# Constant set-up on GpSimd and its hand-over to the TensorEngine for the decay cumulative sum

A Trainium2 kernel in raw Bass, reviewed for correctness before it was run.

## The reference

~~~python
import jax, jax.numpy as jnp
from jax import lax
import numpy as np
D_MODEL = 2048
BATCH = 1
SEQ = 512
DEPTH = 1
D_MIX = D_MODEL
ATTN_WIDTH = D_MIX // 2
LRU_WIDTH = D_MIX - ATTN_WIDTH
ATTN_HEAD_DIM = 128
ATTN_HEADS = ATTN_WIDTH // ATTN_HEAD_DIM
LRU_BLOCKS = 8
LRU_BLOCK_W = LRU_WIDTH // LRU_BLOCKS
CONV_W = 4
LRU_C = 8.0
Q_BLOCK = 128
NORM_EPS = 1e-6
N_IN = 3 * ATTN_WIDTH + ATTN_HEADS + ATTN_WIDTH + LRU_WIDTH + LRU_WIDTH
SPLITS = (ATTN_WIDTH, 2 * ATTN_WIDTH, 3 * ATTN_WIDTH, 3 * ATTN_WIDTH + ATTN_HEADS,
          4 * ATTN_WIDTH + ATTN_HEADS, 4 * ATTN_WIDTH + ATTN_HEADS + LRU_WIDTH)
kernel_name = "hymba_fox_rglru_parallel_heads"
def _rmsnorm(x, g):
    x32 = x.astype(jnp.float32)
    y = x32 * lax.rsqrt(jnp.mean(x32 * x32, axis=-1, keepdims=True) + NORM_EPS)
    return (y * g.astype(jnp.float32)).astype(x.dtype)
def _forgetting_attention(q, k, v, log_f):
    B, S, H, Dh = q.shape
    qh = q.transpose(0, 2, 1, 3)
    kh = k.transpose(0, 2, 1, 3)
    vh = v.transpose(0, 2, 1, 3)
    c = jnp.cumsum(log_f, axis=1).transpose(0, 2, 1)
    kpos = jnp.arange(S)
    scale = ATTN_HEAD_DIM ** -0.5
    n_blocks = S // Q_BLOCK
    def block(i):
        start = i * Q_BLOCK
        qb = lax.dynamic_slice_in_dim(qh, start, Q_BLOCK, axis=2)
        cq = lax.dynamic_slice_in_dim(c, start, Q_BLOCK, axis=2)
        s = jnp.einsum('bhqd,bhkd->bhqk', qb, kh,
                       preferred_element_type=jnp.float32) * scale
        s = s + cq[..., :, None] - c[..., None, :]
        qpos = start + jnp.arange(Q_BLOCK)
        s = jnp.where(kpos[None, :] <= qpos[:, None], s, -jnp.inf)
        p = jax.nn.softmax(s, axis=-1)
        return jnp.einsum('bhqk,bhkd->bhqd', p.astype(vh.dtype), vh)
    out = lax.map(block, jnp.arange(n_blocks))
    return out.transpose(1, 0, 3, 2, 4).reshape(B, S, H * Dh)
def _causal_depthwise_conv(x, w, b):
    y = lax.conv_general_dilated(
        x, w[:, None, :].astype(x.dtype), window_strides=(1,),
        padding=[(CONV_W - 1, 0)], dimension_numbers=('NWC', 'WIO', 'NWC'),
        feature_group_count=x.shape[-1])
    return y + b.astype(x.dtype)
def _rg_lru(x, w_r, b_r, w_i, b_i, lam):
    B, S, C = x.shape
    xb = x.reshape(B, S, LRU_BLOCKS, LRU_BLOCK_W)
    r = jax.nn.sigmoid((jnp.einsum('bsnc,ncd->bsnd', xb, w_r).reshape(B, S, C) + b_r).astype(jnp.float32))
    i = jax.nn.sigmoid((jnp.einsum('bsnc,ncd->bsnd', xb, w_i).reshape(B, S, C) + b_i).astype(jnp.float32))
    log_a = -LRU_C * r * jax.nn.softplus(-lam.astype(jnp.float32))
    a = jnp.exp(log_a)
    mult = jnp.sqrt(-jnp.expm1(2.0 * log_a))
    u = mult * i * x.astype(jnp.float32)
    def combine(left, right):
        a1, b1 = left
        a2, b2 = right
        return a1 * a2, a2 * b1 + b2
    _, h = lax.associative_scan(combine, (a, u), axis=1)
    return h.astype(x.dtype)
def setup_inputs(seed: int = 0) -> dict:
    key = jax.random.key(seed)
    ks = jax.random.split(key, 16)
    f32 = jnp.float32
    x = jax.random.normal(ks[0], (BATCH, SEQ, D_MODEL), f32)
    norm_g = 1.0 + 0.01 * jax.random.normal(ks[1], (DEPTH, D_MODEL), f32)
    w_in = jax.random.normal(ks[2], (DEPTH, D_MODEL, N_IN), f32) * D_MODEL ** -0.5
    b_f = 2.0 + 0.5 * jax.random.normal(ks[3], (DEPTH, ATTN_HEADS), f32)
    conv_w = jax.random.normal(ks[4], (DEPTH, CONV_W, LRU_WIDTH), f32) * CONV_W ** -0.5
    conv_b = 0.01 * jax.random.normal(ks[5], (DEPTH, LRU_WIDTH), f32)
    w_rg = jax.random.normal(ks[6], (DEPTH, LRU_BLOCKS, LRU_BLOCK_W, LRU_BLOCK_W), f32) * LRU_BLOCK_W ** -0.5
    b_rg = 0.01 * jax.random.normal(ks[7], (DEPTH, LRU_WIDTH), f32)
    w_ig = jax.random.normal(ks[8], (DEPTH, LRU_BLOCKS, LRU_BLOCK_W, LRU_BLOCK_W), f32) * LRU_BLOCK_W ** -0.5
    b_ig = 0.01 * jax.random.normal(ks[9], (DEPTH, LRU_WIDTH), f32)
    a0 = jax.random.uniform(ks[10], (DEPTH, LRU_WIDTH), f32, minval=0.9, maxval=0.999)
    lru_lambda = jnp.log(a0) - jnp.log1p(-a0)
    attn_norm_g = 1.0 + 0.01 * jax.random.normal(ks[11], (DEPTH, ATTN_WIDTH), f32)
    lru_norm_g = 1.0 + 0.01 * jax.random.normal(ks[12], (DEPTH, LRU_WIDTH), f32)
    w_out = jax.random.normal(ks[13], (DEPTH, D_MIX, D_MODEL), f32) * D_MIX ** -0.5
    final_norm_g = 1.0 + 0.01 * jax.random.normal(ks[14], (D_MODEL,), f32)
    return {"x": x, "norm_g": norm_g, "w_in": w_in, "b_f": b_f, "conv_w": conv_w,
            "conv_b": conv_b, "w_rg": w_rg, "b_rg": b_rg, "w_ig": w_ig, "b_ig": b_ig,
            "lru_lambda": lru_lambda, "attn_norm_g": attn_norm_g, "lru_norm_g": lru_norm_g,
            "w_out": w_out, "final_norm_g": final_norm_g}
def reference(x, norm_g, w_in, b_f, conv_w, conv_b, w_rg, b_rg, w_ig, b_ig,
              lru_lambda, attn_norm_g, lru_norm_g, w_out, final_norm_g):
    B, S, _ = x.shape
    for l in range(DEPTH):
        h = _rmsnorm(x, norm_g[l])
        proj = jnp.einsum('bsd,dn->bsn', h, w_in[l])
        q, k, v, f_logit, z_attn, x_lru, z_lru = jnp.split(proj, SPLITS, axis=-1)
        log_f = jax.nn.log_sigmoid((f_logit + b_f[l]).astype(jnp.float32))
        attn = _forgetting_attention(q.reshape(B, S, ATTN_HEADS, ATTN_HEAD_DIM),
                                     k.reshape(B, S, ATTN_HEADS, ATTN_HEAD_DIM),
                                     v.reshape(B, S, ATTN_HEADS, ATTN_HEAD_DIM), log_f)
        attn = _rmsnorm(attn, attn_norm_g[l]) * jax.nn.silu(z_attn)
        u = _causal_depthwise_conv(x_lru, conv_w[l], conv_b[l])
        lru = _rg_lru(u, w_rg[l], b_rg[l], w_ig[l], b_ig[l], lru_lambda[l])
        lru = _rmsnorm(lru, lru_norm_g[l]) * jax.nn.silu(z_lru)
        mixed = jnp.concatenate([attn, lru], axis=-1)
        x = x + jnp.einsum('bsm,md->bsd', mixed, w_out[l])
    return _rmsnorm(x, final_norm_g)
_drawn_inputs = setup_inputs
def setup_inputs(seed=0):
    import zlib
    import numpy as np
    out = dict(_drawn_inputs(seed))
    spreads = {}
    factors = {'norm_g': 6.482,
     'conv_b': 16.832,
     'b_rg': 60.085,
     'b_ig': 54.901,
     'attn_norm_g': 64.0,
     'lru_norm_g': 64.0,
     'final_norm_g': 31.045}
    for name, (base, spread) in spreads.items():
        noise = np.random.default_rng([zlib.crc32(name.encode()), seed]).standard_normal(out[name].shape)
        drawn = base * np.exp(spread * noise) if base else spread * noise
        out[name] = __import__('jax').numpy.asarray(drawn.astype(out[name].dtype))
    for name, factor in factors.items():
        out[name] = (out[name] * factor).astype(out[name].dtype)
    return out
~~~

## The kernel before

This version passed the check below.

Parts that the change does not touch are left out, as marked.

~~~python
import concourse.bass as bass
from concourse import mybir
from contextlib import ExitStack
F32 = mybir.dt.float32
F32R = mybir.dt.float32r
ALU = mybir.AluOpType
ACT = mybir.ActivationFunctionType
AX_X = mybir.AxisListType.X
ds = bass.ds
P = 128
S = 512
TT = S // P
D = 2048
KC = D // P
W = D // 2
NH = W // P
EPS = 1e-6
SCALE = float(P) ** -0.5
LRU_C = 8.0
MASKED = -3.0e38
COL_Q, COL_K, COL_V = 0, W, 2 * W
COL_ZA = 3 * W + NH
COL_X = 4 * W + NH
COL_ZL = 5 * W + NH
RING = 4
CREDIT = RING
UCOLS = 1024
AHEAD = 3
VF = W + NH
A_GROUPS = 3
A_COLS = VF // A_GROUPS
A_FIRST = COL_V + (A_GROUPS - 1) * A_COLS
A_UNITS = 8
ROUNDS = 4
SLABS = 5
B_COLS = 2 * P
B_UNITS = 4
SLOTS = SLABS * B_UNITS
QUARTERS = 4
C_COLS = D // QUARTERS
C_UNITS = 8
FIRST, MIDDLE, LAST = slice(0, 704), slice(704, D - C_COLS), slice(D - C_COLS, D)
N_A = A_GROUPS * A_UNITS
N_B = ROUNDS * SLOTS
N_C = QUARTERS * C_UNITS
B0 = N_A
C0 = N_A + N_B
TRI = [0, 128, 384, 768]
TRI_COLS = 1280
PT_AT = [0, 512, 1024, 896]
ATANH = [1.0 / 15, 1.0 / 13, 1.0 / 11, 1.0 / 9, 1.0 / 7, 1.0 / 5, 1.0 / 3]
V_CONVB, V_BR, V_BI, V_LAM, V_GA, V_GL, V_CONVW = range(7)
N_VEC = 10
def hybrid_layer(nc, x, norm_g, w_in, b_f, conv_w, conv_b, w_rg, b_rg, w_ig, b_ig, lru_lambda,
# ... lines 55 to 59 left out
    with ExitStack() as ctx:
# ... lines 61 to 73 left out
        def sem(name):
            return ctx.enter_context(nc.semaphore(name))
# ... lines 76 to 100 left out
        at_pT = region(8 * TRI_COLS)
        pT_hi = sb("pT_hi", [P, TRI_COLS], at_pT, F32R)
        pT_lo = sb("pT_lo", [P, TRI_COLS], at_pT + 4 * TRI_COLS, F32R)
        first_hi = sb("first_hi", [P, 2, S], at_pT, F32R)
        first_lo = sb("first_lo", [P, 2, S], at_pT + 4 * TRI_COLS, F32R)
        at_vh = region(4 * TT * P)
        vh_hi = sb("vh_hi", [P, TT, P], at_vh, F32R)
        vh_lo = own("vh_lo", [P, TT, P], F32R)
        gate_w = own("gate_w", [P, 4, P])
        neg_c = own("neg_c", [NH, S])
        at_neg_c = region(8 * S)
        neg_c_head = sb("neg_c_head", [P, 2, S], at_neg_c)
        gate_hi = sb("gate_hi", [P, 4, P], at_neg_c, F32R)
        gate_lo = sb("gate_lo", [P, 4, P], at_neg_c + 16 * P, F32R)
        neg_c_dram = nc.dram_tensor("neg_c_dram", (NH, S), F32, kind="Internal").ap()
        squares = own("squares", [P, 2, S])
        sum_sq = own("sum_sq", [P, 2, S])
        at_z = region(8 * S)
        z_sig = sb("z_sig", [P, 2, S], at_z)
        u_hi = sb("u_hi", [P, 2, S], at_kq + 12288, F32R)
        u_lo = sb("u_lo", [P, 2, S], at_z, F32R)
        ident = own("ident", [P, P])
        param = own("param", [P, N_VEC * NH])
        param_row = sb("param_row", [N_VEC * NH, P], at_probs + 4 * D)
        upper = sb("upper", [P, P], at_probs + 2 * 4 * TRI_COLS - 4 * P)
        ones = sb("ones", [P, P], at_vh)
        ones_row = sb("ones_row", [1, P], at_v + 4 * D, F32R)
        gain_row = sb("gain_row", [1, D], at_v)
        gain_hi = sb("gain_hi", [1, D], at_kq + 4 * D, F32R)
        gain_lo = sb("gain_lo", [1, D], at_pT, F32R)
        ms_x0 = own("ms_x0", [P, 1])
        ones_col = own("ones_col", [P, 1])
        bf_all = own("bf_all", [P, NH])
        SPC = TT * NH + NH
        sp_in, sp_e, sp_s, sp_s2, sp_q = (
            sb(name, [P, SPC], at_probs + 4 * D + 4 * P + 4 * SPC * i)
            for i, name in enumerate(("sp_in", "sp_e", "sp_s", "sp_s2", "sp_q")))
        softp = own("softp", [P, SPC])
        s8 = own("s8", [P, NH])
        neg_s8 = own("neg_s8", [P, NH])
        ms_x = own("ms_x", [P, TT])
        rstd_x = own("rstd_x", [P, TT])
        cq = own("cq", [P, TT, NH])
        row_max = own("row_max", [P, 2, TT])
        row_sum = own("row_sum", [P, 2, TT])
        row_inv = own("row_inv", [P, 2, TT])
        rstd_g = own("rstd_g", [P, 2 * TT])
        ms_y = own("ms_y", [P, TT, QUARTERS])
        rstd_y = own("rstd_y", [P, TT])
        ms_first = own("ms_first", [P, TT])
        bank = ctx.enter_context(nc.psum_tensor("bank", [P, 8, S], F32))
        x_loaded = [sem(f"x_loaded{t}") for t in range(TT)]
        x_half_loaded = sem("x_half_loaded")
        x_half_squared = sem("x_half_squared")
        table_loaded = sem("table_loaded")
        gain_loaded = sem("gain_loaded")
        gain_hi_ready = sem("gain_hi_ready")
        gain_lo_ready = sem("gain_lo_ready")
        gain_spread = sem("gain_spread")
        gain_ready_act = sem("gain_ready_act")
        gain_ready_dve = sem("gain_ready_dve")
        params_loaded = sem("params_loaded")
        raw_loaded = [sem(f"raw_loaded{s}") for s in range(RING)]
        gate_w_loaded = sem("gate_w_loaded")
        y_loaded = sem("y_loaded")
        gout_loaded = sem("gout_loaded")
        stored = sem("stored")
        consts_ready = sem("consts_ready")
        ident_zero = sem("ident_zero")
        x_squared = sem("x_squared")
        x_var = sem("x_var")
        x_std = sem("x_std")
        xn_ready = sem("xn_ready")
        x_turned = sem("x_turned")
        h_hi_ready = sem("h_hi_ready")
        h_lo_ready = sem("h_lo_ready")
        params_turned = sem("params_turned")
        hi_ready = sem("hi_ready")
        lo_ready = sem("lo_ready")
        unit_used = sem("unit_used")
        v_done = sem("v_done")
        v_copied_act = sem("v_copied_act")
        v_copied_dve = sem("v_copied_dve")
        sp_neg = sem("sp_neg")
        sp_exp = sem("sp_exp")
        sp_ready = sem("sp_ready")
        sp_turned = sem("sp_turned")
        kq_hi_ready = sem("kq_hi_ready")
        kq_ready = sem("kq_ready")
        neg_c_ready = sem("neg_c_ready")
        neg_c_stored = sem("neg_c_stored")
        neg_c_loaded = [sem("neg_c_loaded0"), sem("neg_c_loaded1")]
        scores_done = sem("scores_done")
        c_summed = sem("c_summed")
        cq_copied = sem("cq_copied")
        score_read = sem("score_read")
        biased = sem("biased")
        masked = sem("masked")
        row_maxed = sem("row_maxed")
        max_ready = sem("max_ready")
        exp_done = sem("exp_done")
        inv_ready = sem("inv_ready")
        probs_ready = sem("probs_ready")
        probs_turned = sem("probs_turned")
        pT_hi_ready = sem("pT_hi_ready")
        pT_ready = sem("pT_ready")
        vh_hi_ready = sem("vh_hi_ready")
        vh_ready = sem("vh_ready")
        pv_done = sem("pv_done")
        pv_read = sem("pv_read")
        squared = sem("squared")
        sq_added = sem("sq_added")
        u_begun = sem("u_begun")
        taps = sem("taps")
        u_ready = sem("u_ready")
        u_hi_ready = sem("u_hi_ready")
        u_split = sem("u_split")
        gate_hi_ready = sem("gate_hi_ready")
        gate_ready = sem("gate_ready")
        gates_done = sem("gates_done")
        gates_read = sem("gates_read")
        iu_ready = sem("iu_ready")
        zl_sig = sem("zl_sig")
        zl_read = sem("zl_read")
        act_lru = sem("act_lru")
        decay_ready = sem("decay_ready")
        mult_sq = sem("mult_sq")
        mult_ready = sem("mult_ready")
        drive_ready = sem("drive_ready")
        h_ready = sem("h_ready")
        h_squared = sem("h_squared")
        lru_done = sem("lru_done")
        za_sig = sem("za_sig")
        za_read = sem("za_read")
        mixA_done = sem("mixA_done")
        mix_hi_ready = sem("mix_hi_ready")
        mix_ready = sem("mix_ready")
# ... lines 238 to 254 left out
        KIND_A, KIND_B, KIND_C = (2, A_COLS), (KC // B_UNITS, B_COLS), (2, C_COLS)
# ... lines 256 to 307 left out
        def _(pe):
# ... lines 309 to 311 left out
                return nc.tensor.matmul(dst, a_lo, b_hi, start=False, stop=stop)
            pe.sem_inc(gates_done, 1)
            def turn_x(t):
                for b in range(4):
                    pe.wait_ge(xn_ready, 2 * t + b // 2 + 1)
                    if t >= 1:
                        pe.wait_ge(h_lo_ready, 4 * (t - 1) + b + 1)
                    for j in range(4):
                        k = 4 * b + j
                        mm = nc.tensor.transpose(bank[:, 4 + b, j * P:(j + 1) * P],
                                                 x_in[:, t, k * P:(k + 1) * P], ident[:])
                    mm.then_inc(x_turned, 1)
            def wide(dst, k, t, s, kk, kind, start, stop):
                if kind is KIND_C and k < 2:
                    hi, lo = first_hi[:, k], first_lo[:, k]
                else:
                    hi, lo = hT_hi[:, k], hT_lo[:, k]
                tok = slice(t * P, (t + 1) * P)
                return three(dst, hi[:, tok], lo[:, tok], slot(w_hi, s, kind)[:, kk, :],
                             slot(w_lo, s, kind)[:, kk, :], start, stop)
            pe.wait_ge(consts_ready, 1)
            for b in range(4):
                cols = slice(b * S, (b + 1) * S)
                pe.wait_ge(gain_hi_ready, b + 1)
                nc.tensor.matmul(bank[:, b, :], ones_row[:, :], gain_hi[:, cols], start=True, stop=False)
                pe.wait_ge(gain_lo_ready, b + 1)
                nc.tensor.matmul(bank[:, b, :], ones_row[:, :], gain_lo[:, cols], start=False, stop=True
                                 ).then_inc(gain_spread, 1)
            turn_x(0)
            turn_x(1)
            for half in range(2):
                for t in range(TT):
                    if half == 0:
                        pe.wait_ge(gain_ready_act, 2)
                        pe.wait_ge(gain_ready_dve, 2)
                    for u in range(4 * half, 4 * half + 4):
                        pe.wait_ge(lo_ready, u + 1 + CREDIT)
                        pe.wait_ge(h_lo_ready, 4 * t + u // 2 + 1)
                        for kk in range(2):
                            k = 2 * u + kk
                            mm = wide(bank[:, t, 0:A_COLS], k, t, u % RING, kk, KIND_A, k == 0, k == KC - 1)
                            if k == KC - 1 and t < TT - 1:
                                mm.then_inc(v_done, 1)
                        if t == TT - 1:
                            mm.then_inc(unit_used, 1)
                    if half == 0 and t < TT - 2:
                        turn_x(t + 2)
                    if half == 0 and t == TT - 1:
                        pe.wait_ge(params_loaded, 16 * 8)
                        nc.tensor.transpose(bank[:, 4, 0:N_VEC * NH], param_row[:, :],
                                            ident[0:N_VEC * NH, 0:N_VEC * NH]).then_inc(params_turned, 1)
            with pe.Fori(1, A_GROUPS) as g:
                for u in range(A_UNITS):
                    pe.wait_ge(lo_ready, g * A_UNITS + (u + 1 + CREDIT))
                    for kk in range(2):
                        k = 2 * u + kk
                        for t in range(TT):
                            if k == 0:
                                pe.wait_ge((v_copied_act, v_copied_dve)[t % 2], g * 2 + (t // 2 - 1))
                            mm = wide(bank[:, t, 0:A_COLS], k, t, u % RING, kk, KIND_A, k == 0, k == KC - 1)
                            if k == KC - 1 and t < TT - 1:
                                mm.then_inc(v_done, 1)
                    mm.then_inc(unit_used, 1)
            pe.wait_ge(sp_ready, 1)
            for t in range(TT):
                mm = nc.tensor.transpose(bank[0:NH, 7, t * P:(t + 1) * P], softp[:, t * NH:(t + 1) * NH],
                                         ident[:])
            mm.then_inc(sp_turned, 1)
            nc.tensor.matmul(bank[:, 6, 0:TT * NH], upper[:, :], softp[:, 0:TT * NH], start=True, stop=False)
            for back in range(1, TT):
                mm = nc.tensor.matmul(bank[:, 6, back * NH:TT * NH], ones[:, :],
                                      softp[:, 0:(TT - back) * NH], start=False, stop=back == TT - 1)
            mm.then_inc(c_summed, 1)
            pe.wait_ge(v_copied_act, 2 * A_GROUPS)
            pe.wait_ge(v_copied_dve, 2 * A_GROUPS)
            def unit(g, u, b0):
                pe.wait_ge(lo_ready, g * SLOTS + (B0 + u + 1 + CREDIT))
                hi, lo = slot(w_hi, u % RING, KIND_B), slot(w_lo, u % RING, KIND_B)
                for kk in range(4):
                    k = (u % B_UNITS) * 4 + kk
                    for c in range(2):
                        ch = slice(c * P, (c + 1) * P)
                        mm = three(bank[:, b0 + c, :], hi[:, kk, ch], lo[:, kk, ch], hT_hi[:, k, :],
                                   hT_lo[:, k, :], k == 0, k == KC - 1)
                mm.then_inc(unit_used, 1)
            def scores(g, c):
                if c == 0:
                    pe.wait_ge(za_read, g * 2 + 1)
                    pe.wait_ge(neg_c_ready, 1)
                    pe.wait_ge(cq_copied, 1)
                pe.wait_ge(kq_ready, g * 4 + (3 + c))
                for i in range(TT):
                    if c == 1:
                        pe.wait_ge(score_read, g * 8 + (i + 1))
                    rows, keys = slice(i * P, (i + 1) * P), slice(0, (i + 1) * P)
                    mm = three(bank[:, 4 + i, keys], q_hi[:, c, rows], q_lo[:, c, rows], k_hi[:, c, keys],
                               k_lo[:, c, keys], True, True)
                    mm.then_inc(scores_done, 1)
            def turn_probs(g, c):
                pe.wait_ge(probs_ready, g * 2 + (c + 1))
                if c == 0:
                    pe.wait_ge(score_read, g * 8 + 8)
                else:
                    pe.wait_ge(pT_ready, g * 6 + 3)
                for b, tiles in ((4, (0,)), (5, (1, 3)), (6, (2,))):
                    for j in tiles:
                        for i in range(j, TT):
                            at = PT_AT[j] - 512 * (b - 4) + (i - j) * P
                            mm = nc.tensor.transpose(bank[:, b, at:at + P],
                                                     probs[:, c, TRI[i] + j * P:TRI[i] + (j + 1) * P],
                                                     ident[:])
                    mm.then_inc(probs_turned, 1)
            def values(g, c):
                pe.wait_ge(pT_ready, g * 6 + 3 * (c + 1))
                pe.wait_ge(vh_ready, g * 2 + (c + 1))
                if c == 1:
                    pe.wait_ge(pv_read, g * 2 + 1)
                for j in range(TT):
                    cols = slice(PT_AT[j], PT_AT[j] + S - j * P)
                    mm = three(bank[:, 7, j * P:S], vh_hi[:, j, :], vh_lo[:, j, :], pT_hi[:, cols],
                               pT_lo[:, cols], j == 0, j == TT - 1)
                mm.then_inc(pv_done, 1)
            def gates(g, c):
                if c == 0:
                    pe.wait_ge(gate_ready, g + 1)
                    pe.wait_ge(u_split, g * 2 + 2)
                else:
                    pe.wait_ge(gates_read, g * 2 + 1)
                for gate in range(2):
                    mm = three(bank[:, gate, :], gate_hi[:, 2 * gate + c, :], gate_lo[:, 2 * gate + c, :],
                               u_hi[:, c, :], u_lo[:, c, :], True, True)
                mm.then_inc(gates_done, 1)
            with pe.Fori(0, ROUNDS) as g:
                for u in range(SLOTS):
                    if u in (9, 10):
                        scores(g, u - 9)
                    if u in (11, 13):
                        turn_probs(g, (u - 11) // 2)
                    if u in (12, 14):
                        values(g, (u - 12) // 2)
                    if u in (14, 15):
                        gates(g, u - 14)
                    if u == 18:
                        pe.wait_ge(gates_read, g * 2 + 2)
                    if u == 19:
                        pe.wait_ge(zl_read, g * 2 + 2)
                        pe.wait_ge(pv_read, g * 2 + 2)
                    unit(g, u, (0, 2, 0, 2, 4)[u // B_UNITS])
            pe.wait_ge(sq_added, 4 * ROUNDS)
            for i in range(2 * TT):
                mm = nc.tensor.matmul(bank[:, 6, i:i + 1], sum_sq[:, i // TT, (i % TT) * P:(i % TT + 1) * P],
                                      ones_col[:, :], start=True, stop=True)
            mm.then_inc(ssq_done, 1)
            def project(q, units, tiles):
                for u in units:
                    pe.wait_ge(lo_ready, q * C_UNITS + (C0 + u + 1 + CREDIT))
                    pe.wait_ge(mix_ready, 2 * u + 2)
                    half = u // (C_UNITS // 2)
                    for kk in range(2):
                        k = 2 * u + kk
                        first, last = k % NH == 0, k % NH == NH - 1
                        for t in tiles:
                            if first:
                                if half == 1 and t == 0:
                                    pe.wait_ge(za_read, 2 * ROUNDS + 1)
                                    pe.wait_ge(g_var, 1)
                                pe.wait_ge(y_read, q * 8 + (4 * half + t + 1))
                            mm = wide(bank[:, 4 * half + t, :], k, t, u % RING, kk, KIND_C, first, last)
                            if last and t < TT - 1:
                                mm.then_inc(y_done, 1)
                    if TT - 1 in tiles:
                        mm.then_inc(unit_used, 1)
            with pe.Fori(0, QUARTERS - 1) as q:
                project(q, range(C_UNITS), range(TT))
            project(QUARTERS - 1, range(C_UNITS // 2), range(TT))
            for t in range(TT):
                project(QUARTERS - 1, range(C_UNITS // 2, C_UNITS), (t,))
        @block.scalar
        def _(act):
            def activate(dst, src, f, **kw):
                return nc.scalar.activation(dst, src, f, **kw)
            def split_hi(n, s, cols, loads):
                act.wait_ge(raw_loaded[s], loads * 16)
                act.wait_ge(unit_used, n + 1)
                activate(w_hi[:, s, 0:cols], raw[:, s, 0:cols], ACT.Copy).then_inc(hi_ready, 1)
            act.sem_inc(unit_used, RING)
            act.dma_start(gain_row[:], norm_g).then_inc(gain_loaded, 16)
            act.wait_ge(ident_zero, 2)
            activate(rstd_x[:, 0:1], ones[:, 0:1], ACT.Sqrt).then_inc(table_loaded, 1)
            activate(ones_row[:], ones[0:1, :], ACT.Copy)
            act.wait_ge(table_loaded, 1)
            act.wait_ge(gain_loaded, 16)
            for b in range(4):
                cols = slice(b * S, (b + 1) * S)
                activate(gain_hi[:, cols], gain_row[:, cols], ACT.Copy).then_inc(gain_hi_ready, 1)
            def square_x(t):
                if t == 0:
                    act.wait_ge(x_half_loaded, 16)
                    activate(junk[:, 0:D // 2], x_in[:, 0, 0:D // 2], ACT.Square, accum_out=ms_x0[:]
                             ).then_inc(x_half_squared, 1)
                    act.wait_ge(x_loaded[t], 16)
                    activate(junk[:, D // 2:D], x_in[:, 0, D // 2:D], ACT.Square, accum_out=ms_x[:, 0:1]
                             ).then_inc(x_squared, 1)
                    return
                act.wait_ge(x_loaded[t], 16)
                act.wait_ge(x_half_squared, 1)
                act.wait_ge(x_squared, t)
                activate(junk[:], x_in[:, t, :], ACT.Square, accum_out=ms_x[:, t:t + 1]
                         ).then_inc(x_squared, 1)
            def std_x(t):
                act.wait_ge(x_var, t + 1)
                activate(rstd_x[:, t:t + 1], rstd_x[:, t:t + 1], ACT.Sqrt).then_inc(x_std, 1)
            def h_hi(t):
                for b in range(4):
                    act.wait_ge(x_turned, 4 * t + b + 1)
                    activate(hT_hi[:, 4 * b:4 * b + 4, t * P:(t + 1) * P],
                             bank[:, 4 + b, :].rearrange("p (k n) -> p k n", k=4), ACT.Copy).then_inc(h_hi_ready, 1)
            for t in range(TT):
                square_x(t)
                std_x(t)
                if t < 2:
                    split_hi(2 * t, 2 * t, 2 * A_COLS, 1)
                if t == 0:
                    for b in (2, 3):
                        act.wait_ge(gain_spread, b + 1)
                        activate(gain_in[:, b * S:(b + 1) * S], bank[:, b, :], ACT.Copy).then_inc(gain_ready_act, 1)
                if t >= 1:
                    h_hi(t - 1)
                if t < 2:
                    split_hi(2 * t + 1, 2 * t + 1, 2 * A_COLS, 1)
            h_hi(TT - 1)
            def split_ahead(n):
                split_hi(n, n % RING, 2 * A_COLS if n < N_A else UCOLS, n // RING + 1)
            def copy_v(g):
                col = (A_GROUPS - 1 - g) * A_COLS
                for t in (0, 2):
                    act.wait_ge(v_done, 3 * g + t + 1)
                    activate(v_raw[:, t, col:col + A_COLS], bank[:, t, 0:A_COLS], ACT.Copy
                             ).then_inc(v_copied_act, 1)
            for g in range(A_GROUPS):
                for u in range(A_UNITS):
                    n = g * A_UNITS + u + AHEAD
                    if g == 0 and u == A_UNITS - 1:
                        copy_v(g)
                    if n >= RING:
                        split_ahead(n)
                    if g == 1 and u == 0:
                        act.wait_ge(sp_neg, 1)
                        activate(sp_e[:], sp_e[:], ACT.Exp).then_inc(sp_exp, 1)
                if g > 0:
                    copy_v(g)
            def split_round(g, u):
                n = B0 + u + AHEAD
                split_hi(g * SLOTS + n, n % RING, UCOLS, g * SLABS + (n // RING + 1))
            def to_hi(g, dst, b0, slot_end):
                act.wait_ge(unit_used, g * SLOTS + (B0 + slot_end + RING))
# ... lines 568 to 659 left out
                    if u == 17:
                        for c in range(2):
                            act.wait_ge(mult_sq, g * 2 + (c + 1))
                            activate(r_gate[:, c, :], r_gate[:, c, :], ACT.Sqrt).then_inc(mult_ready, 1)
                    if u == 18:
                        for c in range(2):
                            act.wait_ge(h_ready, g * 2 + (c + 1))
                            act.wait_ge(sq_added, g * 4 + (c + 1))
                            activate(squares[:, c:c + 1, :], mix[:, ds(g * 2 + (NH + c), 1), :],
                                     ACT.Square).then_inc(squared, 1)
                        with act.If_eq(act.to_reg(g), ROUNDS - 1):
                            for k in range(2):
                                activate(first_hi[:, k, :], mix[:, k, :], ACT.Copy).then_inc(mix_hi_ready, 1)
                    if u == 19:
                        act.wait_ge(lru_done, g * 2 + 2)
                        act.wait_ge(sq_added, g * 4 + 4)
                        act.wait_ge(unit_used, g * SLOTS + (B0 + 20 + RING))
                        for c in range(2):
                            activate(z_sig[:, c, :], bank[:, 4 + c, :], ACT.Sigmoid).then_inc(za_sig, 1)
            def mix_hi(k):
                if k == NH - 2:
                    act.wait_ge(mixA_done, 2 * ROUNDS)
                activate(hT_hi[:, k, :], mix[:, k, :], ACT.Copy).then_inc(mix_hi_ready, 1)
            act.wait_ge(unit_used, C0 + RING)
            for u in range(C_UNITS):
                if u == 0:
                    mix_hi(2)
                    mix_hi(3)
                split_ahead(C0 + u + AHEAD)
                if 1 <= u < 4:
                    for k in range(4 * u, 4 * u + 4):
                        mix_hi(k)
                if u == 1:
                    act.wait_ge(g_var, 1)
                    activate(rstd_g[:], rstd_g[:], ACT.Sqrt).then_inc(g_std, 1)
                if u == 4:
                    act.wait_ge(mix_ready, KC)
                    act.dma_start(y[:], x[0].rearrange("(t p) d -> p t d", p=P)).then_inc(y_loaded, 16)
                    act.dma_start(gain_out[:], final_norm_g.partition_broadcast(P)).then_inc(gout_loaded, 16)
            def square_y(q, after=None):
                for t in range(TT):
                    act.wait_ge(y_read, q * 8 + (8 + 4 + t + 1))
                    activate(junk[:, t * C_COLS:(t + 1) * C_COLS], y[:, t, ds(q * C_COLS, C_COLS)], ACT.Square,
                             accum_out=ms_y[:, t, ds(q, 1)]).then_inc(y_squared, 1)
                    if after:
                        after(t)
                act.wait_ge(y_squared, q * TT + TT)
            with act.Fori(1, QUARTERS - 1) as q:
                for u in range(C_UNITS):
                    n = C0 + u + AHEAD
                    split_hi(q * C_UNITS + n, n % RING, UCOLS, q * 2 + (n // RING + 1))
                    if u == 1:
                        square_y(q - 1)
            q = QUARTERS - 1
            for u in range(C_UNITS - AHEAD):
                split_ahead(C0 + q * C_UNITS + u + AHEAD)
                if u == 1:
                    square_y(q - 1)
            def scale_y(t):
                act.wait_ge(y_var, t + 1)
                activate(rstd_y[:, t:t + 1], rstd_y[:, t:t + 1], ACT.Sqrt).then_inc(y_std, 1)
                act.wait_ge(y_rstd, t + 1)
                activate(y[:, t, MIDDLE], y[:, t, MIDDLE], ACT.Copy, scale=rstd_y[:, t:t + 1]
                         ).then_inc(y_final_act, 1)
            act.wait_ge(y_gained, q * TT)
            square_y(q, scale_y)
        @block.gpsimd
        def _(pool):
            nc.gpsimd.memset(ident[:], 0.0).then_inc(ident_zero, 1)
            nc.gpsimd.memset(ones[:], 1.0).then_inc(ident_zero, 1)
            pool.wait_ge(ident_zero, 2)
            nc.gpsimd.affine_select(out=ident[:], in_=ident[:], compare_op=ALU.not_equal, fill=1.0,
                                    base=0, pattern=[[-1, P]], channel_multiplier=1).then_inc(consts_ready, 1)
            nc.gpsimd.affine_select(out=upper[:], in_=ones[:], compare_op=ALU.is_ge, fill=0.0,
                                    base=0, pattern=[[1, P]], channel_multiplier=-1).then_inc(consts_ready, 1)
            nc.gpsimd.memset(ones_col[:], 1.0).then_inc(consts_ready, 1)
            nc.gpsimd.memset(sum_sq[:], 0.0).then_inc(consts_ready, 1)
            for n in range(RING):
                pool.wait_ge(hi_ready, n + 1)
                nc.gpsimd.tensor_tensor(w_lo[:, n, 0:2 * A_COLS], raw[:, n, 0:2 * A_COLS],
                                        w_hi[:, n, 0:2 * A_COLS].bitcast(F32), ALU.subtract
                                        ).then_inc(lo_ready, 1)
            def mask(g, c):
                for i in range(TT):
                    wait_alone(pool, biased, g * 8 + (4 * c + i + 1))
                    at = TRI[i] + i * P
                    nc.gpsimd.affine_select(out=probs[:, c, at:at + P], in_=probs[:, c, at:at + P],
                                            compare_op=ALU.is_ge, fill=masked_fill, base=0,
                                            pattern=[[-1, P]], channel_multiplier=1).then_inc(masked, 1)
            def add_squares(g, group, c):
                pool.wait_ge(squared, g * 4 + (2 * group + c + 1))
                if c:
                    pool.wait_ge(sq_added, g * 4 + (2 * group + c))
                nc.gpsimd.tensor_tensor(sum_sq[:, group, :], sum_sq[:, group, :], squares[:, c, :],
                                        ALU.add).then_inc(sq_added, 1)
            masked_fill = nc.gpsimd.to_reg(MASKED)
            with pool.Fori(0, ROUNDS) as g:
                mask(g, 0)
                mask(g, 1)
                for group in range(2):
                    for c in range(2):
                        add_squares(g, group, c)
                pool.wait_ge(sq_added, g * 4 + 4)
            with pool.Fori(0, QUARTERS - 1) as q:
                pool.wait_ge(gout_loaded, 16)
                for t in range(TT):
                    pool.wait_ge(y_squared, q * TT + (t + 1))
                    chunk = y[:, t, ds(q * C_COLS, C_COLS)]
                    nc.gpsimd.tensor_tensor(chunk, chunk, gain_out[:, ds(q * C_COLS, C_COLS)], ALU.mult
                                            ).then_inc(y_gained, 1)
        @block.vector
        def _(dve):
            steps = [0]
            def step(ins):
                steps[0] += 1
                ins.then_inc(dve_step, 1)
                dve.wait_ge(dve_step, steps[0])
            def split_lo(n, s, cols):
                dve.wait_ge(hi_ready, n + 1)
                nc.vector.tensor_tensor(w_lo[:, s, 0:cols], raw[:, s, 0:cols], w_hi[:, s, 0:cols].bitcast(F32),
                                        ALU.subtract).then_inc(lo_ready, 1)
            def split_ahead(n):
                split_lo(n, n % RING, 2 * A_COLS if n < N_A else UCOLS)
            dve.sem_inc(lo_ready, CREDIT)
            dve.sem_inc(za_read, 1)
            dve.sem_inc(y_read, 8)
            def normalise(t):
                dve.wait_ge(x_squared, t + 1)
                if t == 0:
                    dve.wait_ge(x_half_squared, 1)
                    step(nc.vector.tensor_tensor(ms_x[:, 0:1], ms_x[:, 0:1], ms_x0[:], ALU.add))
                nc.vector.tensor_scalar(rstd_x[:, t:t + 1], ms_x[:, t:t + 1], 1.0 / D, EPS, ALU.mult,
                                        ALU.add).then_inc(x_var, 1)
                dve.wait_ge(x_std, t + 1)
                step(nc.vector.reciprocal(rstd_x[:, t:t + 1], rstd_x[:, t:t + 1]))
                for cols, gain_ready in ((slice(0, D // 2), gain_ready_dve), (slice(D // 2, D), gain_ready_act)):
                    dve.wait_ge(gain_ready, 2)
                    nc.vector.scalar_tensor_tensor(out=x_in[:, t, cols], in0=x_in[:, t, cols],
                                                   scalar=rstd_x[:, t:t + 1], in1=gain_in[:, cols],
# ... lines 799 to 1067 left out
_INS = ['x', 'norm_g', 'w_in', 'b_f', 'conv_w', 'conv_b', 'w_rg', 'b_rg', 'w_ig', 'b_ig', 'lru_lambda',
        'attn_norm_g', 'lru_norm_g', 'w_out', 'final_norm_g']
def kernel(**inputs):
# ... lines 1071 to 1075 left out
    for name in _INS:
        a = np.ascontiguousarray(inputs[name])
        arrays[f"in_{name}_dram"] = a
        args.append(nc.dram_tensor(f"in_{name}_dram", a.shape, mybir.dt.from_np(a.dtype),
                                   kind="ExternalInput").ap())
    args.append(nc.dram_tensor("out_dram", inputs['x'].shape, F32, kind="ExternalOutput").ap())
# ... lines 1082 to 1085 left out
~~~

## The change

The semaphore that counts the two opening GpSimd fills is renamed from `ident_zero` to `fills_done`, since it covers both the zeroed `ident` and the all-ones `ones`. The TensorEngine also waits for all four constant-building instructions before it multiplies by `upper` and `ones` for the cumulative sum of the forget gates. The dependency on the triangular matrix is thus stated where it is used, not inherited from other waits.

~~~diff
--- before.py
+++ after.py
@@ -165,9 +165,9 @@
         y_loaded = sem("y_loaded")
         gout_loaded = sem("gout_loaded")
         stored = sem("stored")
         consts_ready = sem("consts_ready")
-        ident_zero = sem("ident_zero")
+        fills_done = sem("fills_done")
         x_squared = sem("x_squared")
         x_var = sem("x_var")
         x_std = sem("x_std")
         xn_ready = sem("xn_ready")
@@ -376,8 +376,9 @@
             for t in range(TT):
                 mm = nc.tensor.transpose(bank[0:NH, 7, t * P:(t + 1) * P], softp[:, t * NH:(t + 1) * NH],
                                          ident[:])
             mm.then_inc(sp_turned, 1)
+            pe.wait_ge(consts_ready, 4)
             nc.tensor.matmul(bank[:, 6, 0:TT * NH], upper[:, :], softp[:, 0:TT * NH], start=True, stop=False)
             for back in range(1, TT):
                 mm = nc.tensor.matmul(bank[:, 6, back * NH:TT * NH], ones[:, :],
                                       softp[:, 0:(TT - back) * NH], start=False, stop=back == TT - 1)
@@ -495,9 +496,9 @@
                 act.wait_ge(unit_used, n + 1)
                 activate(w_hi[:, s, 0:cols], raw[:, s, 0:cols], ACT.Copy).then_inc(hi_ready, 1)
             act.sem_inc(unit_used, RING)
             act.dma_start(gain_row[:], norm_g).then_inc(gain_loaded, 16)
-            act.wait_ge(ident_zero, 2)
+            act.wait_ge(fills_done, 2)
             activate(rstd_x[:, 0:1], ones[:, 0:1], ACT.Sqrt).then_inc(table_loaded, 1)
             activate(ones_row[:], ones[0:1, :], ACT.Copy)
             act.wait_ge(table_loaded, 1)
             act.wait_ge(gain_loaded, 16)
@@ -724,11 +725,11 @@
             act.wait_ge(y_gained, q * TT)
             square_y(q, scale_y)
         @block.gpsimd
         def _(pool):
-            nc.gpsimd.memset(ident[:], 0.0).then_inc(ident_zero, 1)
-            nc.gpsimd.memset(ones[:], 1.0).then_inc(ident_zero, 1)
-            pool.wait_ge(ident_zero, 2)
+            nc.gpsimd.memset(ident[:], 0.0).then_inc(fills_done, 1)
+            nc.gpsimd.memset(ones[:], 1.0).then_inc(fills_done, 1)
+            pool.wait_ge(fills_done, 2)
             nc.gpsimd.affine_select(out=ident[:], in_=ident[:], compare_op=ALU.not_equal, fill=1.0,
                                     base=0, pattern=[[-1, P]], channel_multiplier=1).then_inc(consts_ready, 1)
             nc.gpsimd.affine_select(out=upper[:], in_=ones[:], compare_op=ALU.is_ge, fill=0.0,
                                     base=0, pattern=[[1, P]], channel_multiplier=-1).then_inc(consts_ready, 1)
~~~

## The check

The check is the build for the chip, then a run in the instruction-level simulator with its race detector on. The run must end, and the outputs must be finite and agree with the reference within bounds. The ways it can end:

A. it passes
B. a data race: two accesses to the same memory (SBUF, PSUM or DRAM) that nothing orders, a PSUM bank conflict among them
C. a semaphore race: a wait that different increments can meet, or an increment or clear that is not ordered with a wait and can change what the wait sees
D. deadlock or hang: instructions wait on each other for ever, whether the build finds the cycle, the simulator stops, or the run times out
E. NaN or inf turns up in an output or on the way
F. wrong values: finite, but they differ from the reference by more than the check allows
G. a read of memory that was never written or still holds another tile's data, or an access out of bounds
H. the build refuses the kernel: no space, an operand or instruction that the hardware rules do not allow, or a check of the builder such as low-precision accumulation
I. the chip stops the program with an error

## The review, before the run

The change has two parts: a rename of one semaphore, and one extra TensorEngine wait. No operand, shape, address, bank or instruction order on any engine changes.

**New wait, count.** `pe.wait_ge(consts_ready, 4)` needs four increments. GpSimd issues exactly four that are visible:
- the `affine_select` on `ident` (1)
- the `affine_select` on `upper` (2)
- the `memset` of `ones_col` (3)
- the `memset` of `sum_sq` (4)

All four stand outside any loop, and the wait also stands outside any loop, after `pe.Fori(1, A_GROUPS)`. So 4 is reachable and is the final value. Nothing visible lowers the semaphore.

**New wait, deadlock.** GpSimd reaches the fourth increment after a single wait, `pool.wait_ge(fills_done, 2)`. That wait is met by its own two memsets just above. None of the four instructions depends on TensorE, ScalarE, VectorE or a DMA, so no cycle can run through the new wait. GpSimd's first outside dependency is `pool.wait_ge(hi_ready, n + 1)`, which comes later.

The wait follows `mm.then_inc(sp_turned, 1)`, so consumers of the transposed softplus are not held back by it.

**New wait, semaphore race.** All visible increments of `consts_ready` come from one engine in one program order. The existing `pe.wait_ge(consts_ready, 1)` for `ident` already relied on the first of them being the one on `ident`. The value 4 is the total, so no subset of the increments can satisfy it.

**`upper` and `ones` at the matmul.** GpSimd writes both and TensorE reads both. Even before the change an indirect order existed. GpSimd's four `w_lo` splits come after the constants and increment `lo_ready`. TensorE waits on `lo_ready` at `u + 1 + CREDIT` throughout the first group. The new wait is therefore a direct edge that is already satisfied when reached. It removes no edge.

**Aliased storage.** `ones` shares `at_vh` with `vh_hi`, and `upper` lies in the `probs` region. Their later overwriters must follow the cumulative-sum matmuls. Those matmuls still end in `mm.then_inc(c_summed, 1)` on the last one, so that hand-over is unchanged. The new wait only places their start no earlier than before.

**PSUM.** Bank 6 holds the cumulative sum and bank 7 the transposes. The first matmul has `start=True` over columns `0:TT * NH` and the later ones accumulate with `start=False`. A wait between the transposes and this group does not touch the written-bits, since the group starts after it.

**Renamed semaphore.** The allocation, both `then_inc` calls, `pool.wait_ge(fills_done, 2)` and `act.wait_ge(fills_done, 2)` all use the new name. The count stays at two increments, both from GpSimd, against waits of 2. ScalarE reads `ones` only after both fills. GpSimd's selects read `ident` and `ones` after the same wait, which orders them behind both fills. The number of semaphores is unchanged.

**`ones_col` and `sum_sq`.** Their later readers are ordered as before. `sum_sq` is added to by GpSimd and reaches TensorE through `pe.wait_ge(sq_added, 4 * ROUNDS)`. Extra coverage of them by the new wait is harmless.

**Numerics and uninitialised reads.** No arithmetic is altered, and nothing is read earlier than before.

**Least trusted place.** The rename reaches into a file shown only in part. A remaining `ident_zero` in an omitted section would stop the build with an undefined name. An omitted clear or foreign increment of `consts_ready` would upset the count of 4. Neither is likely: the fills semaphore serves only the two early consumers shown, and the earlier `wait_ge(consts_ready, 1)` would already have been ambiguous with a second incrementer ordered neither with that wait nor with the increment it counts.

A 0.95, B 0.01, C 0.01, D 0.01, E 0.002, F 0.003, G 0.003, H 0.01, I 0.002.

Forecast: A

## The result

The version passed the check.

## Why

The change adds one wait and renames one semaphore. It holds because the wait's count is reachable, its producer depends on nothing after it, and no edge was removed.

**The count of 4.** Four GpSimd instructions increment `consts_ready`, each once and outside any loop: the `affine_select` into `ident`, the `affine_select` into `upper`, the `memset` of `ones_col` and the `memset` of `sum_sq`. The wait `pe.wait_ge(consts_ready, 4)` also runs once, after `pe.Fori(1, A_GROUPS)`. The value 4 is the total of the printed increments, so no partial set of them can meet it. With 5, and no further increment in the lines left out, the TensorEngine would have waited for ever. With 1 the wait would have named only `ident`, because `upper` brings the second increment.

**No cycle.** In code order the holder, GpSimd, reaches its fourth increment behind one wait only, `pool.wait_ge(fills_done, 2)`, which its own two memsets meet. Its first dependence on another engine is `pool.wait_ge(hi_ready, n + 1)`, after all four increments. Had the fourth increment stood after the split loop, it would have depended on ScalarE and on the weight loads. That would still have been no cycle at this place, but the edge would no longer be free of outside progress.

**`upper` and `ones` at the matmul.** The kernel before the change passed without this wait, which decides that the wait is not needed for this check. The older order can be counted:
- VectorE gives `lo_ready` a credit of 4 with `dve.sem_inc(lo_ready, CREDIT)`.
- In the first half for `t = 0`, unit `u = 3` waits for 3 + 1 + 4 = 8.
- The split of unit 4 must first pass `act.wait_ge(unit_used, n + 1)`, a value of 5.
- `unit_used` holds only its initial 4 until `t == TT - 1`.

GpSimd's loop splits units 0 to 3, so VectorE's splits should begin at unit 4, though its calls are not printed. On that reading the 8 can only be the credit plus the four GpSimd splits, which follow the constants in GpSimd's program. The new wait states directly what this chain already gave.

**The rename.** Allocation, two increments and two waits all read `fills_done`. If one increment had been left on a separate, still allocated `ident_zero`, `fills_done` would have stopped at 1 and both GpSimd and ScalarE would have waited for ever. With the old allocation gone, a leftover name would have failed when the program was built. The pass shows that no such leftover use was reached, the parts not printed included.

**Storage used again.** `ones` lies at `at_vh` with `vh_hi`, and `upper` lies in the `probs` region. The matmuls that read them still end with `mm.then_inc(c_summed, 1)`. The consumers of `c_summed` are not printed, but the change touches neither them nor the increment. Banks 6 and 7 keep their instructions and flags.

**Not settled.** Each version's pass covers the run that was simulated. A run with `consts_ready` at 2, which would already cover both operands, was not run. Any cost or gain in time was not measured.

## On a chip

A simulator pass leaves open how far consecutive GpSimd instructions overlap across its cores on the device, since the Trainium skill's GPSIMD Engine Reference says consecutive GpSimd instructions are no barrier between its cores. By the code, the two selects wait for both fills and the TensorEngine now waits for all four completions, so at this place the TensorEngine does not rely on the order in which the four finish. The earlier `pe.wait_ge(consts_ready, 1)` still relies on the first increment being the one on `ident`. No run on a chip is shown.

## The review in hindsight

The review was right, and the deciding step was the count: "GpSimd issues exactly four that are visible", together with the remark that GpSimd reaches the fourth behind only its own two memsets. Those two facts close the hang and the semaphore race for the new wait, as far as the printed increments go. The remark that the edge "removes no edge" closes the data race, given that the earlier version passed.

One step was thinner than it looks. The review rests the older indirect order on "TensorE waits on `lo_ready` at `u + 1 + CREDIT` throughout the first group" without asking whose increments can meet that value. `lo_ready` is raised by VectorE too, through the credit and through `split_lo`. The claim is true, but it needs a bound on unit 4, such as the `unit_used` one, to exclude VectorE's splits from the 8. The forecast did not depend on it.

The doubt about a leftover `ident_zero` was fairly placed on lines not printed, and the pass closes it for every line the build executed.

## What to carry to other kernels

When a wait is added, count every increment of its semaphore over all loops and check that the value is reachable. Then list what the incrementing engine itself waits for before the last of them; look there for any entry that depends, directly or through other engines, on work behind the new wait. When a semaphore is renamed, check the allocation, every increment and every wait as one set. An order inherited through a semaphore raised by several engines has to be counted engine by engine, starting credit included.
